# A change to a kernel

A Trainium2 kernel in raw Bass. Each change is traced through the code before it is run; then its result is given, and at the end why.

## The inputs

From the reference program:

~~~python
D_MODEL = 1024
BATCH = 1
SEQ = 128
DEPTH = 2
DEC_BATCH = 1
DEC_SEQ = 512
PAST_LEN = 256
GRID_W = 64
EPS = 1e-6
ROPE_THETA = 10000.0
BLOCK = 128
N_BRANCH = 3
A_HEADS = 8
A_NOPE = 64
A_ROPE = 32
A_QK = A_NOPE + A_ROPE
A_V = 64
Q_LORA = 384
KV_LORA = 256
B_GROUPS = 8
B_WIDTH = 512
B_CHUNK = 128
C_HEADS = 8
C_KV_HEADS = 2
C_GROUP = C_HEADS // C_KV_HEADS
C_HEAD_DIM = 64
WINDOW = 128
P_HEADS = 8
N_KEYS = 128
N_EXPERTS = N_KEYS * N_KEYS
P_QDIM = 256
P_TOPK = 16
TOKEN_BLOCK = 128
IN_SIZES = (Q_LORA, KV_LORA, A_ROPE, 2 * B_WIDTH, C_HEADS * C_HEAD_DIM,
            C_KV_HEADS * C_HEAD_DIM, C_KV_HEADS * C_HEAD_DIM, N_BRANCH * D_MODEL)
IN_DIM = sum(IN_SIZES)
IN_OFFSETS = tuple(sum(IN_SIZES[:i + 1]) for i in range(len(IN_SIZES) - 1))
kernel_name = 'hybrid_diffusion_prefix_trunk_step'
~~~

The reference program's inputs, by name, type and shape:

~~~text
x_prompt: float32 [1, 128, 1024]
x_sample: float32 [1, 512, 1024]
c: float32 [1, 1024]
cache_mla_ckv: float32 [1, 2, 256, 256]
cache_mla_krope: float32 [1, 2, 256, 32]
cache_swa_k: float32 [1, 2, 256, 2, 64]
cache_swa_v: float32 [1, 2, 256, 2, 64]
c_ctx: float32 [1024]
w_mod: float32 [2, 1024, 6144]
b_mod: float32 [2, 6144]
g_attn_norm: float32 [2, 1024]
w_in: float32 [2, 1024, 5536]
g_q_lora: float32 [2, 384]
w_uq: float32 [2, 384, 768]
g_kv_lora: float32 [2, 256]
w_ukv: float32 [2, 256, 1024]
g_qk_a_q: float32 [2, 96]
g_qk_a_k: float32 [2, 96]
w_o_a: float32 [2, 512, 1024]
g_v_b: float32 [2, 512]
w_s_b: float32 [2, 8, 128, 128]
b_s_b: float32 [2, 8, 128]
w_o_b: float32 [2, 512, 1024]
g_qk_c_q: float32 [2, 64]
g_qk_c_k: float32 [2, 64]
sink_c: float32 [2, 8]
w_o_c: float32 [2, 512, 1024]
w_out: float32 [2, 1024, 1024]
g_ffn_norm: float32 [2, 1024]
w_pq: float32 [2, 1024, 2048]
peer_keys: float32 [2, 8, 2, 128, 128]
peer_u: float32 [2, 16384, 1024]
peer_v: float32 [2, 16384, 1024]
~~~

## The kernel

This version passes the check below. Parts that the changes do not touch are left out, as marked.

~~~python
from contextlib import ExitStack
import concourse.bass as bass
from concourse import mybir
ALU = mybir.AluOpType
ACT = mybir.ActivationFunctionType
AX = mybir.AxisListType
F32 = mybir.dt.float32
U32 = mybir.dt.uint32
P = 128
D = 1024
L = 2
NT = 5
NKT = NT + 2
DK = D // P
EPS = 1e-6
H = 8
NOPE, ROPE, AQK = 64, 32, 96
QL, KVL = 384, 256
CD, CKV = 64, 2
TOPK = 16
NEXP = 128 * 128
SLOTS = H * TOPK
NEG = -1e30
LOW = -3.0e38
GELU_A = 0.7978845608028654
GELU_B = 0.044715
GAINS = {}
# ... lines 28 to 31 left out
NG = _at
UNIT = 2048
UNITS = ([(("mod", b, k), 2048) for b in range(12) for k in range(2)]
# ... lines 35 to 46 left out
UNO = {}
# ... lines 48 to 51 left out
WTOTAL = _at
NU = 3
TILES = (0, 1, 2, 3, 4)
CTX = (5, 6)
def key_tiles(t):
    return [0] if t == 0 else [1, 2, 3, 4, 5, 6]
def window_tiles(t):
    return [0] if t == 0 else [5, 6] + [k for k in (t - 1, t, t + 1) if 1 <= k <= 4]
def unit_tiles(t, m):
    return window_tiles(t) if m else key_tiles(t)
# ... lines 62 to 96 left out
def attention(l):
# ... lines 98 to 100 left out
    for u in range(n + 2):
        if u < n:
            s += [("s", l) + units[u]]
        if 1 <= u <= n:
            s += [("PT", l) + units[u - 1]]
        if u % H == 5 and u + 3 < n:
            s += [("qT", l) + units[u + 3][:2]]
        if u >= 2:
            t, m, h = units[u - 2]
            s += [("O", l, t, m, h)]
            if h == H - 1:
                s += [("om", l, t, m)]
            if m == 0 and h == 1 and t:
                s += [("oT", l, t - 1, 0), ("oT", l, t - 1, 1)]
    return s + [("oT", l, NT - 1, 0), ("oT", l, NT - 1, 1), ("rows2", l), ("keys", l), ("g2", l, 0)]
def turn(l, t, u, alone):
    s = [("tk2", l, t, u, j) for j in range(6)]
    return s + ([("tkx", l, t, u), ("tkg", l, t, u)] if alone else [])
def merge(l, gid):
    tiles = GROUPS[gid]
# ... lines 121 to 127 left out
    for j, t in enumerate(tiles):
        s += [("o", l, t, 1), ("n2", l, t)]
        s += [("hT2", l, tiles[j - 1])] if j else []
    return s + [("hT2", l, tiles[-1])]
def route(l, gid, early=None):
    s = []
    for q in range(17):
        s += [("pq", l, gid, q)] if q < 16 else []
        if q:
            s += [("sc", l, gid, q - 1)] + [("tk1", l, gid, q - 1, j) for j in range(len(GROUPS[gid]))]
        if q and q % 4 == 0 and early is not None:
            s += turn(l, early, q // 4 - 1, True)
    return s
def choose(l, t):
    return [i for u in range(4) for i in turn(l, t, u, False)] + [("tkx", l, t, 0), ("tkg", l, t, 0)]
GROUPS = {0: (0, 1, 2), 1: (3, 4)}
LAST_GROUP = max(GROUPS)
GROUP_OF = {t: g for g, ts in GROUPS.items() for t in ts}
def mod_items(l):
    s = []
    for c in range(6):
        s += [("bmod", l, c), ("mod", l, 2 * c), ("mod", l, 2 * c + 1), ("modst", l, c)]
    return s
ETILES = [(l, t) for l in range(L) for t in range(NT)]
def pieces(items):
    s = []
    for i in items:
        n = {"g": 4, "o": 4, "p": 2, "pq": 4}.get(i[0], 1)
        s += [("part", i, j, n) for j in range(n - 1)] + [i]
    return s
def cost(item):
    k = item[0]
    if k == "part":
        k, n = item[1][0], len(GROUPS[item[1][2]]) if item[1][0] == "pq" else 1
    else:
        n = len(GROUPS[item[2]]) if k in ("pq", "sc") else 1
    return {"mod": 7.0, "hT2": 1.2, "g": 1.76, "p": 1.76, "mT": 1.2, "o": 1.76, "pq": .5 * n, "sc": .25 * n,
            "n2": 3.0, "tk2": 1.5, "tk1": 1.0}.get(k, 0.1)
class Line:
    def __init__(self):
        self.points = []
    def put(self, at, items):
        self.points += [(at, i) for i in items]
    def spread(self, a, b, items):
        total = sum(cost(i) for i in items)
        at = 0.0
        for i in items:
            at += cost(i)
            self.points.append((a + (b - a) * at / total, i))
    def slots(self, l):
        n = l * NT * SLOTS
        for s in range(NT * SLOTS):
            self.put(s, [("E", n + s)])
            self.put(s + .4, [("Ea", n + s)])
            self.put(s + LAG, [("Emm", n + s)])
        for t in range(NT):
            end = (t + 1) * SLOTS - 1 + LAG
            self.put(end + .1, [("ea", l, t), ("ex", l, t)])
            after = [("sw", l, t, 0), ("sw", l, t, 1), ("ew", l, t)] + ([("g2", l, 1)] if t == 0 else []) + ([("y", t)] if l == L - 1 else [])
            self.put(end + 2.1, after)
    def items(self):
        return [i for _, i in sorted(self.points, key=lambda p: p[0])]
LAG = 1.6
# ... lines 191 to 211 left out
ITEMS = schedule()
PLACE = {it: i for i, it in enumerate(ITEMS)}
assert len(PLACE) == len(ITEMS)
NUMBER = {}
# ... lines 216 to 219 left out
ONE = ("mod", "kv", "cq", "ukv", "u", "uq", "v", "vm", "qc", "kc", "g", "p", "o", "ckvT", "cqT", "kcT", "sc", "pq", "sw")
PAIR = ("hT1", "hT2", "kaT", "mT", "qT", "s", "PT", "oT")
BANK, BEFORE, ACC_BEFORE = {}, {}, {}
# ... lines 223 to 225 left out
def _take(it, bank, n):
    BANK[it] = 512 * bank
    BEFORE[it] = sorted({h for b in range(bank, bank + n) for h in _held[b]})
    for b in range(bank, bank + n):
        _held[b] = (("om",) + it[1:4] if it[0] == "O" else it,)
        _used[b] = max(PLACE[it], PLACE.get(("part", it, 0, 2), 0), PLACE.get(("part", it, 0, 4), 0))
for _it in ITEMS:
    _k = _it[0]
    if _k == "part" and _it[2] == 0:
        _it, _k = _it[1], _it[1][0]
    elif _it in BANK or _k == "part":
        continue
    if _k == "Emm" and _it[1] % (NT * SLOTS) == 0:
        _open = True
        ACC_BEFORE[_it[1]] = sorted({h for b in range(4) for h in _held[b]})
    elif _k == "ew" and _it[2] == NT - 1:
        _open = False
        for _b in range(4):
# ... lines 244 to 251 left out
HEADS = [it for it in ITEMS if it[0] == "s"]
WIDTH = {"n1": (1, D), "ckvN": (1, KVL), "cqN": (1, QL), "kaN": (H, AQK), "qaN": (H, AQK), "vN": (1, 512), "kcN": (CKV, CD), "qcN": (H, CD)}
STAT = {}
NSTAT = 0
_n = 0
for _it in ITEMS:
    if _it[0] == "sqr":
        if _it[1:] == (_it[1], "n1", 0):
            NSTAT = 0
# ... lines 261 to 263 left out
MERGED_BEFORE = {}
# ... lines 265 to 292 left out
LOADS = []
LOAD_NO = {}
FINAL_ITEM = {}
# ... lines 296 to 303 left out
NEXT_LOADS, SPACE, TURN = {}, [], []
_lying = [None] * NU
_turns = [0] * NU
for _n, _b in enumerate(LOADS):
    _r = min(range(NU), key=lambda r: -1 if _lying[r] is None else PLACE[FINAL_ITEM[_lying[r]]])
    if _lying[_r] is not None:
        NEXT_LOADS.setdefault(FINAL_ITEM[_lying[_r]], []).append(_n)
    _lying[_r] = _b
# ... lines 312 to 314 left out
NSLOT = len(ETILES) * SLOTS
NBUF = 9
BUF = []
# ... lines 318 to 322 left out
SAME, TURN_OF = {}, {}
_at = {}
for _n, _b in enumerate(BUF):
    SAME[_n], _k = _at.get(_b, (None, 0))
    _at[_b] = (_n, _k + 1)
    TURN_OF[_n] = _k + 1
FIRST_IN = {(l, b): min(n for n in range(NSLOT) if BUF[n] == b and ETILES[n // SLOTS][0] == l) for l in range(L) for b in range(NBUF)}
FINAL_IN = {(l, b): max(n for n in range(NSLOT) if BUF[n] == b and ETILES[n // SLOTS][0] == l) for l in range(L) for b in range(NBUF)}
for _e, (_l, _t) in enumerate(ETILES):
    if _e >= 2:
        assert PLACE[("tk2", _l, _t, 0, 0)] > PLACE[("Emm", SLOTS * (_e - 1) - 1)]
    assert PLACE[("tkg", _l, _t, 0)] < PLACE[("E", SLOTS * _e)]
    if _t == 0:
        for _u in range(4):
            assert PLACE[("tkg", _l, _t, _u)] < PLACE[("E", SLOTS * _e + 32 * _u)]
def build(nc, ins, outs):
    with ExitStack() as ctx:
        sb = lambda n, s, d=F32: ctx.enter_context(nc.sbuf_tensor(n, s, d))
        semaphore = lambda n: ctx.enter_context(nc.semaphore(n))
# ... lines 342 to 349 left out
        bs = sb("bs", [P, H])
        cond = sb("cond", [P, DK, 2])
        csig = sb("csig", [P, DK * 2])
        ss = sb("ss", [P, NSTAT])
        rstd = sb("rstd", [P, NSTAT])
# ... lines 355 to 361 left out
        W0, HT0, R0 = NT * 1792, NT * 1792 + NU * UNIT, NT * 1792 + NU * UNIT + NT * D
        arena = sb("arena", [P, R0 + 22928])
        ar = lambda a, n: arena[:, a:a + n]
        at = lambda a, n: ar(R0 + a, n)
        zt = lambda t: ar(1792 * t, 1792)
        wring = [ar(W0 + r * UNIT, UNIT) for r in range(NU)]
        hT = lambda t: ar(HT0 + D * t, D).rearrange("p (k n) -> p k n", k=DK)
        hT_of = lambda ts: ar(HT0 + D * ts[0], D * len(ts)).rearrange("p (t k n) -> p t k n", t=len(ts), k=DK)
        kaT = arena[0:AQK, R0:R0 + 7168].rearrange("p (h t) -> p h t", h=H)
        va = lambda k: at(7168 + 512 * k, 512)
        kcT = arena[0:CD, R0 + 10752:R0 + 12544].rearrange("p (g t) -> p g t", g=CKV)
        vc = lambda k: at(12544 + P * k, P)
        scale1 = [at(12288 + D * c, D) for c in range(2)]
        shift1 = [at(14336 + D * c, D) for c in range(2)]
        grow1 = at(16384, D)
        scr = lambda a, n: at(17408 - 720 + a, n)
        hbuf = lambda t: scr(720 + D * (t % 2), D)
        z0 = lambda t: scr(288 * t, 288)
        kr_ctx = scr(1440, 64)
        ckvT_ctx = scr(1504, 512).rearrange("p (k t) -> p k t", k=2)
        zq = lambda t: scr(2016 + QL * t, QL)
        kbuf = lambda k: scr(3936 + 768 * (k % 2), 768)
        latT = lambda t: scr(5472 + QL * (t % 2), QL)
        vb = lambda t: scr(512 * t, 512)
        kcb = lambda t: scr(2560 + P * t, P)
        modrow = lambda c: arena[0:2, 1792 * (c % 2):1792 * (c % 2) + D]
        otok = scr(0, D)
        pb = lambda j: scr(1024 + 776 * (j % 2), 776)
        ptb = lambda j: scr(2576 + 768 * (j % 2), 768)
        qTb = lambda m: scr(4112 + D * m, D)
        oT = lambda t: zt(t)[:, 0:1536].rearrange("p (k n) -> p k n", k=12)
        merged = lambda t: at(8192 + D * GROUPS[GROUP_OF[t]].index(t), D)
        sg = lambda j: at(11264 + 512 * (j % 2), 512)
        rows2 = [[at((0 if c == 0 else 12288) + D * j, D) for j in range(3)] for c in range(2)]
        keys = at(15360, 2048).rearrange("p (q n) -> p q n", q=16)
        pqb = lambda q: at(17408 + QL * (q % 2), QL)
        scb = lambda q: at(18176 + QL * (q % 2), QL)
        cand = at(18944, 512)
        g2 = at(19456, D)
        cross = at(20480, D)
        diag = [at(21504 + P * r, P) for r in range(4)]
        index = [at(22016 + P * r, P).bitcast(U32) for r in range(2)]
        gate = [at(22272 + P * r, P) for r in range(2)]
        h2 = lambda t: zt(t)[:, 0:D]
        top_v = lambda t: zt(t)[:, 1024:1280]
        top_i = lambda t: zt(t)[:, 1280:1536].bitcast(U32)
        ring = [at(2048 * r, 2048) for r in range(4)] + [front[:, 0:2048], ar(HT0, 2048), ar(HT0 + 2048, 2048), at(8192, 2048), at(10240, 2048)]
        tmpk = [sq[:, 256 * r:256 * (r + 1)] for r in range(2)]
        _e = [R0 + 22528]
        def take(n):
            _e[0] += n
            return arena[:, _e[0] - n:_e[0]]
        i16f = take(64)
        cv = take(32)
        ci = take(32).bitcast(U32)
        cab = take(64).bitcast(U32)
        cabf = take(64)
        sel = take(64)
        esum = take(8)
        dots, gel, wts = (take(16) for _ in range(3))
        assert _e[0] <= R0 + 22928
        ps = ctx.enter_context(nc.psum_tensor("ps", [P, 8, 512], F32))
        acc = [ps[:, 2 * h:2 * h + 2, :].rearrange("p a n -> p (a n)") for h in range(2)]
        fps = ps[:, :, :].rearrange("p a n -> p (a n)")
        def psum(item):
            a = BANK[item]
            return fps[:, a:a + (D if item[0] in PAIR else 512)]
        modd = [nc.dram_tensor(f"mod_rows{l}", [2, 6144], F32, kind="Internal").ap() for l in range(L)]
        full_sem = {k: semaphore(f"full_{k}") for k in ONE + PAIR + ("O",)}
        ready_sem = {k: semaphore(f"ready_{k}") for k in ONE + PAIR + (
            "consts", "ex", "ew", "n1", "ckvN", "cqN", "kaN", "qaN", "vN", "kcN", "qcN", "om", "n2", "tk1", "tk2", "tkx", "tkg", "ea")}
        full = lambda *item: (full_sem[item[0]], NUMBER[item])
        ready = lambda *item: (ready_sem[item[0]], NUMBER[item])
        x_in, const_in, consts_in, cond_in = semaphore("x_in"), semaphore("const_in"), semaphore("consts_in"), semaphore("cond_in")
        cond_sig, cond_ready, const_ready = semaphore("cond_sig"), semaphore("cond_ready"), semaphore("const_ready")
        w_land = [semaphore(f"w_land{b}") for b in range(NU)]
        bmod_in, mod_stored = semaphore("bmod_in"), [semaphore(f"mod_stored{b}") for b in range(2)]
        rows1_in, rows2_in, g2_in = semaphore("rows1_in"), semaphore("rows2_in"), semaphore("g2_in")
        ctx_in, keys_in = semaphore("ctx_in"), semaphore("keys_in")
        sums_ready, mean_ready, root_ready = semaphore("sums_ready"), semaphore("mean_ready"), semaphore("root_ready")
        latents_stored, kv_stored, y_stored = semaphore("latents_stored"), semaphore("kv_stored"), semaphore("y_stored")
        max_ready = semaphore("max_ready")
        ob_ready = semaphore("ob_ready")
        merge_ready = semaphore("merge_ready")
        row_land = [semaphore(f"row_land{b}") for b in range(NBUF)]
        dot_done, masks_in = semaphore("dot_done"), semaphore("masks_in")
        diag_done, slot_used, acc_free = semaphore("diag_done"), semaphore("slot_used"), semaphore("acc_free")
        def block_in(b):
            return wring[SPACE[LOAD_NO[b]]][:, 0:UNO[b[2]][2]]
        def h2_of_slot(n):
            return h2(ETILES[n // SLOTS][1])
        block = ctx.enter_context(nc.Block())
        @block.sync
        def _(sp):
            def load(n):
                l, _, name = LOADS[n]
                _, at, size = UNO[name]
                src = ins["weights"][l:l + 1, at:at + P * size].rearrange("a (p n) -> (a p) n", p=P)
                sp.dma_start(wring[SPACE[n]][:, 0:size], src).then_inc(w_land[SPACE[n]], 16)
            row = lambda name, l: ins[name][l:l + 1]
            to_all = lambda r: r.partition_broadcast(P).rearrange("p a n -> p (a n)")
            for item in ITEMS:
                kind = item[0]
                l = item[1] if len(item) > 1 else None
                if kind == "start":
                    sp.dma_start(cond[:], ins["cond"]).then_inc(cond_in, 16)
                    for n in range(NU):
                        load(n)
                    sp.dma_start(ident[:], ins["ident"]).then_inc(const_in, 16)
                    sp.dma_start(mask, ins["mask"]).then_inc(masks_in, 16)
                    sp.dma_start(rope, ins["rope"]).then_inc(masks_in, 16)
                    for t in range(NT):
                        src = ins["x_prompt"][0] if t == 0 else ins["x_sample"][0, (t - 1) * P:t * P, :]
                        sp.dma_start(x[:, t, :], src).then_inc(x_in, 16)
                elif kind == "consts":
                    if l:
                        sp.wait_ge(slot_used, FINAL_IN[0, 4] + 1)
                        sp.dma_start(mask, ins["mask"]).then_inc(masks_in, 16)
                        sp.dma_start(rope, ins["rope"]).then_inc(masks_in, 16)
                    sp.dma_start(gains, to_all(row("gains", l))).then_inc(consts_in, 16)
                    sp.dma_start(bs[:], row("b_s", l).rearrange("a p n -> (a p) n")).then_inc(consts_in, 16)
                elif kind == "bmod":
                    c = item[2]
                    n = l * 6 + c
                    if n >= 2:
                        sp.wait_ge(mod_stored[n % 2], 16 * (n // 2))
                    if l and c < 2:
                        sp.wait_ge(dot_done, 2 * SLOTS)
                    src = row("b_mod", l)[:, c * D:(c + 1) * D].partition_broadcast(2).rearrange("p a n -> p (a n)")
                    sp.dma_start(modrow(c), src).then_inc(bmod_in, 16)
                elif kind == "modst":
                    c = item[2]
                    sp.wait_ge(*ready("mod", l, 2 * c + 1))
                    sp.dma_start(modd[l][:, c * D:(c + 1) * D], modrow(c)).then_inc(mod_stored[c % 2], 16)
                elif kind == "rows1":
                    for e in range(2):
                        sp.wait_ge(mod_stored[e], 16 * (3 * l + 1))
                    if l:
                        sp.wait_ge(*ready("n2", 0, NT - 1))
                        sp.wait_ge(*full("sc", 0, LAST_GROUP, 15))
                    for dst, k in ((scale1, 1), (shift1, 0)):
                        for c in range(2):
                            sp.dma_start(dst[c], to_all(modd[l][c:c + 1, k * D:(k + 1) * D])).then_inc(rows1_in, 16)
                    sp.dma_start(grow1, to_all(row("g_norm", l)[:, 0:D])).then_inc(rows1_in, 16)
                elif kind == "rows2":
                    for e in range(2):
                        sp.wait_ge(mod_stored[e], 16 * (3 * l + 3))
                    sp.wait_ge(*ready("oT", l, NT - 1, 1))
                    for j, k in enumerate((2, 4, 3)):
                        for c in range(2):
                            sp.dma_start(rows2[c][j], to_all(modd[l][c:c + 1, k * D:(k + 1) * D])).then_inc(rows2_in, 16)
                    sp.dma_start(cross, to_all(row("g_norm", l)[:, D:2 * D])).then_inc(rows2_in, 16)
                elif kind == "g2":
                    c = item[2]
                    if c:
                        sp.wait_ge(*ready("ew", l, 0))
                    sp.dma_start(g2, to_all(modd[l][c:c + 1, 5 * D:6 * D])).then_inc(g2_in, 16)
                elif kind == "outlat":
                    sp.wait_ge(*ready("ckvN", l, 0))
                    sp.dma_start(outs["new_mla_ckv"][0, l], z0(0)[:, 0:KVL]).then_inc(latents_stored, 16)
                    sp.dma_start(outs["new_mla_krope"][0, l], z0(0)[:, KVL:288]).then_inc(latents_stored, 16)
                elif kind == "outkv":
                    sp.wait_ge(*ready("kcN", l, 0))
                    sp.dma_start(outs["new_swa_k"][0, l].rearrange("p g n -> p (g n)"), kcb(0)).then_inc(kv_stored, 16)
                    sp.dma_start(outs["new_swa_v"][0, l].rearrange("p g n -> p (g n)"), vc(0)).then_inc(kv_stored, 16)
                elif kind == "ctx":
                    sp.wait_ge(*ready("hT1", l, NT - 1))
                    sp.dma_start(ckvT_ctx, row("ctx_ckvT", l).rearrange("a p k t -> (a p) k t")).then_inc(ctx_in, 16)
                    sp.dma_start(kr_ctx, row("ctx_kr", l).rearrange("a p n -> (a p) n")).then_inc(ctx_in, 16)
                    sp.dma_start(kcT[:, :, NT * P:], row("ctx_kT", l).rearrange("a p g t -> (a p) g t")).then_inc(ctx_in, 16)
                    sp.dma_start(at(12544 + NT * P, 2 * P).rearrange("p (t n) -> p t n", t=2), row("ctx_v", l).rearrange("a p t n -> (a p) t n")).then_inc(ctx_in, 16)
                elif kind == "keys":
                    sp.dma_start(keys, row("keysT", l).rearrange("a p q n -> (a p) q n")).then_inc(keys_in, 16)
                elif kind == "y":
                    t = item[1]
# ... lines 537 to 546 left out
        def _(pool):
# ... lines 548 to 550 left out
            for item in ITEMS:
                if item[0] == "sqr":
                    number, a = STAT[item[1:]]
                    cols, width = WIDTH[item[2]]
                    pool.wait_ge(sums_ready, number)
                    nc.gpsimd.tensor_scalar(ss[:, a:a + cols], ss[:, a:a + cols], 1.0 / width, EPS, ALU.mult, ALU.add).then_inc(mean_ready, 1)
                    pool.wait_ge(mean_ready, number)
                    nc.gpsimd.tensor_tensor(rstd[:, a:a + cols], ss[:, a:a + cols], mhalf[:].to_broadcast([P, cols]), ALU.pow).then_inc(root_ready, 1)
                elif item[0] == "qT" and item[2:] == (0, 0):
                    l = item[1]
                    for n in range(l * NT * SLOTS, (l + 1) * NT * SLOTS):
                        t, slot = n // SLOTS % NT, n % SLOTS
                        if slot % 32 == 0:
                            pool.wait_ge(*ready("tk2", l, t, slot // 32, 5))
                        if n == FIRST_IN[l, BUF[n]] and BUF[n] == 4:
                            pool.wait_ge(*ready("oT", l, NT - 1, 1))
                        if SAME[n] is not None:
                            pool.wait_ge(slot_used, SAME[n] + 1)
                        if n == FIRST_IN[l, BUF[n]] and BUF[n] == 5:
                            pool.wait_ge(*full("pq", l, GROUP_OF[1], 15))
                        if n == FIRST_IN[l, BUF[n]] and BUF[n] in (6, 7, 8):
                            pool.wait_ge(*full("pq", l, LAST_GROUP, 15))
                        pool.indirect_dma_start(
                            out=ring[BUF[n]], out_offset=None, in_=ins["experts"],
                            in_offset=bass.IndirectOffsetOnAxis(ap=index[n // SLOTS % 2][:, slot:slot + 1], axis=0)
                        ).then_inc(row_land[BUF[n]], 16)
        @block.tensor
        def _(pe):
            MM = nc.tensor.matmul
            TR = nc.tensor.transpose
            landed = set()
            def weight(b):
                if b not in landed:
                    landed.add(b)
                    n = LOAD_NO[b]
                    pe.wait_ge(w_land[SPACE[n]], 16 * TURN[n])
                return block_in(b)
            def project(dst, lhs, blocks, cols, steps):
                for k in steps:
                    w = weight(blocks[k // 4]).rearrange("p (k n) -> p k n", k=4)
                    last = MM(dst[:, 0:cols], lhs[:, k, :], w[:, k % 4, :], start=k == 0, stop=k == DK - 1)
                return last
            pe.wait_ge(cond_ready, 1)
            for item in ITEMS:
                if item[0] == "part":
                    _, item, piece, count = item
                else:
                    count = {"g": 4, "o": 4, "p": 2, "pq": 4}.get(item[0], 1) if (("part", item, 0, 2) in PLACE or ("part", item, 0, 4) in PLACE) else 1
                    piece = count - 1
                kind = item[0]
                l = item[1] if len(item) > 1 else None
                if item in BANK:
                    if piece == 0:
                        for before in BEFORE[item]:
                            pe.wait_ge(*ready(*before))
                    dst = psum(item)
                done = lambda op: op.then_inc(full_sem[kind], 1) if piece == count - 1 else op
                steps = lambda n: range(piece * n // count, (piece + 1) * n // count)
                blocks = blocks_of(item)
                if kind == "mod":
                    for k in range(DK):
                        w = weight(blocks[k // 4]).rearrange("p (k n) -> p k n", k=4)
                        last = MM(dst[0:2, :], cond[:, k, :], w[:, k % 4, :], start=k == 0, stop=k == DK - 1)
                    done(last)
                elif kind == "hT1":
                    t = item[2]
                    if t == 0 and l == 0:
                        pe.wait_ge(const_in, 16)
                    pe.wait_ge(*ready("n1", l, t))
                    for k in range(DK):
                        last = TR(dst[:, k * P:(k + 1) * P], hbuf(t)[:, k * P:(k + 1) * P], ident[:])
                    done(last)
                elif kind == "hT2":
                    t = item[2]
                    pe.wait_ge(*ready("n2", l, t))
                    for k in range(DK):
                        last = TR(dst[:, k * P:(k + 1) * P], h2(t)[:, k * P:(k + 1) * P], ident[:])
                    done(last)
                elif kind in ("kv", "cq", "u", "v", "qc", "kc"):
                    t = item[2]
                    if kind == "kv":
                        pe.wait_ge(*ready("hT1", l, t))
                    cols = {"kv": 288, "cq": QL, "kc": 256}.get(kind, 512)
                    done(project(dst, hT(t), blocks, cols, steps(DK)))
                elif kind == "ckvT":
                    t = item[2]
# ... lines 637 to 640 left out
                elif kind == "ukv":
                    k0, half = item[2:]
                    if k0 in CTX:
                        pe.wait_ge(ctx_in, 64 * (l + 1))
# ... lines 645 to 649 left out
                    for k in range(2):
                        last = MM(dst, src[:, k, :], w[:, k, half * 512:(half + 1) * 512], start=k == 0, stop=k == 1)
                    done(last)
                elif kind == "kaT":
# ... lines 654 to 664 left out
                elif kind == "uq":
                    t, half = item[2:]
                    pe.wait_ge(*ready("cqT", l, t))
                    w = weight(blocks[0]).rearrange("p (k n) -> p k n", k=3)
                    for k in range(3):
                        last = MM(dst[:, 0:384], latT(t)[:, k * P:(k + 1) * P], w[:, k, :], start=k == 0, stop=k == 2)
                    done(last)
                elif kind == "vm":
# ... lines 673 to 675 left out
                    for g in range(H):
                        last = MM(dst[:, g * 64:(g + 1) * 64], w[:, g, :], vb(t)[:, g * 64:(g + 1) * 64], start=True, stop=True)
                    done(last)
                elif kind == "kcT":
# ... lines 680 to 695 left out
                elif kind == "s":
# ... lines 697 to 712 left out
                    while c < len(ks):
                        n = 1
                        while c + n < len(ks) and ks[c + n] == ks[c] + n and (c + n) % 4:
                            n += 1
                        masks = [(c + d, int(ks[c + d] > t)) for d in range(n) if m and t and ks[c + d] < 5 and ks[c + d] != t]
                        last = MM(dst[:, c * P:(c + n) * P], q, run[:, g, ks[c] * P:(ks[c] + n) * P], start=True, stop=not masks)
                        for e, (pos, side) in enumerate(masks):
                            last = MM(dst[:, pos * P:(pos + 1) * P], ident[:], mask[:, side, :], start=False, stop=e == len(masks) - 1)
                        c += n
                    if m:
# ... lines 723 to 821 left out
        def _(act):
            A = nc.scalar.activation
            act.wait_ge(cond_in, 16)
            A(csig[:], cond[:].rearrange("p k s -> p (k s)"), ACT.Tanh, scale=0.5).then_inc(cond_sig, 1)
            for item in ITEMS:
                kind = item[0]
# ... lines 828 to 926 left out
                elif kind == "ex":
                    t = item[2]
                    e = l * NT + t
                    act.wait_ge(slot_used, SLOTS * (e + 1))
                    if e:
                        act.wait_ge(*full("sw", *ETILES[e - 1], 1))
                    A(cross[0:64, :], acc[1][0:64, :], ACT.Copy)
                    out(A(cross[64:128, :], acc[0][64:128, :], ACT.Copy))
                elif kind == "Ea":
                    n = item[1]
                    c, s = n % 16, n % SLOTS
                    act.wait_ge(dot_done, n + 1)
                    A(gel[:, c:c + 1], dots[:, c:c + 1], ACT.Gelu_apprx_tanh)
                    act.drain()
                    A(wts[:, c:c + 1], gel[:, c:c + 1], ACT.Copy, scale=gate[n // SLOTS % 2][:, s:s + 1])
                    act.drain()
                    if n >= 4:
# ... lines 944 to 946 left out
        def _(dve):
            V = nc.vector
            TT, TS, STT = V.tensor_tensor, V.tensor_scalar, V.scalar_tensor_tensor
            V.memset(iota[:], 0.0)
            dve.drain()
            for w in (1, 2, 4, 8):
                TS(iota[:, w:2 * w], iota[:, 0:w], float(w), None, ALU.add)
                dve.drain()
            dve.wait_ge(cond_sig, 1)
            cflat = cond[:].rearrange("p k s -> p (k s)")
            STT(csig[:], csig[:], 1.0, cflat, ALU.add, ALU.mult)
            dve.drain()
            TS(cflat, csig[:], 0.5, None, ALU.mult).then_inc(cond_ready, 1)
            def gain(name, heads):
                a, n = GAINS[name]
                return gains[:, a:a + n].unsqueeze(1).to_broadcast([P, heads, n])
            def root():
                a, y, t = s1[:], r1[:], t1[:]
                TS(a, a, 1.0 / D, EPS, ALU.mult, ALU.add)
                dve.drain()
                TS(t.bitcast(U32), a.bitcast(U32), 1, None, ALU.logical_shift_right)
                dve.drain()
                TS(y.bitcast(U32), t.bitcast(U32), -1.0, 1597463007.0, ALU.mult, ALU.add)
                dve.drain()
                for _ in range(3):
                    STT(t, y, y, a, ALU.mult, ALU.mult)
                    dve.drain()
                    TS(t, t, -0.5, 1.5, ALU.mult, ALU.add)
                    dve.drain()
                    TT(y, y, t, ALU.mult)
                    dve.drain()
            def head_norm(src3, heads, n, gname, r):
                TT(src3, src3, r.unsqueeze(2).to_broadcast([P, heads, n]), ALU.mult)
                dve.drain()
                TT(src3, src3, gain(gname, heads), ALU.mult)
                dve.drain()
            def rotate(src3, heads, half, tile, at):
                c = rope[:, tile - 1, at:at + half].unsqueeze(1).to_broadcast([P, heads, half])
                s = rope[:, tile - 1, at + half:at + 2 * half].unsqueeze(1).to_broadcast([P, heads, half])
                a, b = src3[:, :, 0:half], src3[:, :, half:2 * half]
                t = sq[:, 0:2 * heads * half].rearrange("p (e h n) -> p e h n", e=2, h=heads)
                TT(t[:, 0], a, s, ALU.mult)
                TT(t[:, 1], b, s, ALU.mult)
# ... lines 990 to 993 left out
                TT(a, a, t[:, 1], ALU.subtract)
                TT(b, b, t[:, 0], ALU.add)
                dve.drain()
            def top16(vals, inds, src, tmp):
                V.max(vals[:, 0:8], src)
                dve.drain()
                V.max_index(inds[:, 0:8], vals[:, 0:8], src)
                V.match_replace(tmp, vals[:, 0:8], src, LOW)
                dve.drain()
                V.max(vals[:, 8:16], tmp)
                dve.drain()
                V.max_index(inds[:, 8:16], vals[:, 8:16], tmp)
            heads_of = lambda a, h: a.rearrange("p (h n) -> p h n", h=h)
            wide = [P, 2, 16, 16]
            c4 = cand.rearrange("p (h a b) -> p h a b", h=2, a=16)
            cv3 = cv.rearrange("p (h k) -> p h k", h=2)
            for item in ITEMS:
                kind = item[0]
                l = item[1] if len(item) > 1 else None
                done = lambda op: op.then_inc(ready_sem[kind], 1)
                if kind == "start":
                    dve.wait_ge(const_in, 16)
                    dve.wait_ge(masks_in, 32)
                elif kind == "consts":
                    dve.wait_ge(consts_in, 32 * (l + 1))
                    dve.wait_ge(masks_in, 32 * (l + 1))
                    for name, d in (("qa", AQK), ("qc", CD)):
                        a, n = GAINS[name]
                        last = TS(gains[:, a:a + n], gains[:, a:a + n], float(d) ** -0.5, None, ALU.mult)
                    done(last)
                    dve.drain()
                elif kind == "mod":
                    b = item[2]
                    c = b // 2
                    if b % 2 == 0:
                        dve.wait_ge(bmod_in, 16 * (6 * l + c + 1))
                    dve.wait_ge(*full(*item))
                    row = modrow(c)[:, b % 2 * 512:(b % 2 + 1) * 512]
                    if c == 2:
                        TT(row, psum(item)[0:2, :], row, ALU.add)
                        dve.drain()
                        done(TS(row, row, 0.5, None, ALU.mult))
                    else:
                        done(TT(row, psum(item)[0:2, :], row, ALU.add))
                elif kind == "sqr":
                    what, t = item[2:]
                    a = STAT[item[1:]][1]
                    heads, width = WIDTH[what]
                    if what == "n1":
                        src = x[:, t, :]
                        if (l, t) == (0, 0):
                            dve.wait_ge(x_in, 16 * NT)
                    elif what == "ckvN":
                        dve.wait_ge(*ready("kv", l, t))
                        src = z0(t)[:, 0:KVL]
                    elif what == "cqN":
                        dve.wait_ge(*ready("cq", l, t))
                        src = zq(t)
                    elif what == "vN":
                        dve.wait_ge(*ready("v", l, t))
                        src = vb(t)
                    elif what == "kaN":
                        src = heads_of(kbuf(t), H)
                        if t == CTX[0]:
                            dve.wait_ge(ctx_in, 64 * (l + 1))
# ... lines 1059 to 1071 left out
                    if heads == 1:
                        V.tensor_tensor_reduce(out=sq[:, 0:width], in0=src, in1=src, scale=1.0, scalar=0.0,
                                               op0=ALU.mult, op1=ALU.add, accum_out=ss[:, a:a + 1]).then_inc(sums_ready, 1)
                    else:
                        w3 = heads_of(sq[:, 0:heads * width], heads)
                        TT(w3, src, src, ALU.mult)
                        dve.drain()
                        V.tensor_reduce(ss[:, a:a + heads], w3, AX.X, ALU.add).then_inc(sums_ready, 1)
                    dve.drain()
                elif kind in WIDTH:
# ... lines 1082 to 1084 left out
                    r = rstd[:, a:a + heads]
                    if kind == "n1" and t == 0:
                        dve.wait_ge(rows1_in, 80 * (l + 1))
                        for c in range(2):
                            STT(scale1[c], scale1[c], 1.0, grow1, ALU.add, ALU.mult)
                        dve.drain()
                    dve.wait_ge(root_ready, number)
                    if kind == "n1":
# ... lines 1093 to 1095 left out
                        dve.drain()
                        done(TT(hbuf(t), hbuf(t), shift1[min(t, 1)], ALU.add))
                        dve.drain()
                    elif kind in ("ckvN", "cqN", "vN"):
# ... lines 1100 to 1127 left out
                elif kind == "vm":
                    t = item[2]
                    dve.wait_ge(*ready("u", l, t))
                    dve.wait_ge(*full(*item))
                    done(TT(heads_of(sq[:, 0:512], H), heads_of(psum(item), H), bs[:].unsqueeze(2).to_broadcast([P, H, 64]), ALU.add))
                    dve.drain()
                    TT(zt(t)[:, 0:512], zt(t)[:, 0:512], sq[:, 0:512], ALU.mult).then_inc(ob_ready, 1)
                    dve.drain()
                elif kind == "s":
# ... lines 1137 to 1139 left out
                    dve.wait_ge(*full(*item))
                    V.tensor_reduce(negm[:, c:c + 1], psum(item)[:, 0:n], AX.X, ALU.max, negate=True).then_inc(max_ready, 1)
                elif kind == "om":
                    t, m = item[2:]
# ... lines 1144 to 1153 left out
                elif kind == "p":
# ... lines 1155 to 1166 left out
                    else:
                        done(STT(sq[:, 0:512], sg(j), 1.0, psum(item), ALU.add, ALU.mult))
                        dve.drain()
                        TT(m, m, sq[:, 0:512], ALU.add).then_inc(merge_ready, 1)
                        dve.drain()
                elif kind == "o":
# ... lines 1173 to 1200 left out
                elif kind == "tk2":
# ... lines 1202 to 1204 left out
                    if j == 0:
                        if u == 0 and e0 >= 2:
                            dve.wait_ge(slot_used, SLOTS * (e0 - 1))
                        v4 = top_v(t)[:, u * 64:(u + 1) * 64].rearrange("p (h e k) -> p h e k", h=2, e=2)
                        TT(c4, v4[:, :, 0, :].unsqueeze(3).to_broadcast(wide), v4[:, :, 1, :].unsqueeze(2).to_broadcast(wide), ALU.add)
# ... lines 1210 to 1246 left out
                elif kind == "E":
                    n = item[1]
                    dve.wait_ge(row_land[BUF[n]], 16 * TURN_OF[n])
                    V.tensor_tensor_reduce(out=sq[:], in0=ring[BUF[n]][:, 0:D], in1=h2_of_slot(n), scale=1.0, scalar=0.0,
                                           op0=ALU.mult, op1=ALU.add, accum_out=dots[:, n % 16:n % 16 + 1]).then_inc(dot_done, 1)
                    dve.drain()
                elif kind == "ea":
                    t = item[2]
                    e = l * NT + t
                    dve.wait_ge(slot_used, SLOTS * (e + 1))
                    if t < 2:
                        dve.wait_ge(g2_in, 16 * (2 * l + t + 1))
# ... lines 1259 to 1263 left out
                elif kind == "ew":
                    t = item[2]
                    for c in range(2):
                        half = slice(c * 512, (c + 1) * 512)
                        dve.wait_ge(*full("sw", l, t, c))
                        TT(sq[:, half], psum(("sw", l, t, c)), g2[:, half], ALU.mult).then_inc(ready_sem["sw"], 1)
                    dve.drain()
                    done(TT(x[:, t, :], x[:, t, :], sq[:], ALU.add))
# ... lines 1272 to 1318 left out
    cond = np.concatenate([a["c_ctx"][None], a["c"]], axis=0)
# ... lines 1320 to 1327 left out
    row, col = (pos // 64).astype(np.float32), (pos % 64).astype(np.float32)
# ... lines 1329 to 1336 left out
_OUTS = {
# ... lines 1338 to 1340 left out
def kernel(**inputs):
    import concourse.bacc as _bacc
    from concourse.bass_utils import run_bass_kernel_spmd as _run
    nc = _bacc.Bacc("TRN2", target_bir_lowering=False, num_devices=1)
    arrays = lay_out(inputs)
    ins = {n: nc.dram_tensor(f"in_{n}", v.shape, mybir.dt.from_np(v.dtype), kind="ExternalInput").ap() for n, v in arrays.items()}
    outs = {n: nc.dram_tensor(f"out_{n}", s, F32, kind="ExternalOutput").ap() for n, s in _OUTS.items()}
    build(nc, ins, outs)
    r = _run(nc, [{f"in_{n}": v for n, v in arrays.items()}], core_ids=[0])
    return tuple(r.results[0][f"out_{n}"] for n in _OUTS)
~~~

## The check

Each version is built for the chip and then run in the instruction-level simulator with its race detector on. The run must end, and the outputs must be finite and agree with the reference within bounds. A version can fail by a data race, a semaphore race, a deadlock, NaN or inf, wrong values, a read of memory that it has not written, or a refusal by the build. The simulator fills memory that was never written with NaN and refuses most reads of bytes that still belong to an earlier tile.

## Change 1, to the kernel above

~~~diff
--- before.py
+++ after.py
@@ -146,7 +146,8 @@
 def mod_items(l):
     s = []
     for c in range(6):
-        s += [("bmod", l, c), ("mod", l, 2 * c), ("mod", l, 2 * c + 1), ("modst", l, c)]
+        s += [("bmod", l)] if c == 0 else []
+        s += [("mod", l, 2 * c), ("mod", l, 2 * c + 1)] + ([("modst", l, (c - 1) // 4)] if c in (1, 5) else [])
     return s
 ETILES = [(l, t) for l in range(L) for t in range(NT)]
 def pieces(items):
@@ -384,7 +385,7 @@
         latT = lambda t: scr(5472 + QL * (t % 2), QL)
         vb = lambda t: scr(512 * t, 512)
         kcb = lambda t: scr(2560 + P * t, P)
-        modrow = lambda c: arena[0:2, 1792 * (c % 2):1792 * (c % 2) + D]
+        modrow = lambda c, g: arena[32 * g:32 * g + 2, 256 * c:256 * (c + 1)]
         otok = scr(0, D)
         pb = lambda j: scr(1024 + 776 * (j % 2), 776)
         ptb = lambda j: scr(2576 + 768 * (j % 2), 768)
@@ -435,7 +436,7 @@
         x_in, const_in, consts_in, cond_in = semaphore("x_in"), semaphore("const_in"), semaphore("consts_in"), semaphore("cond_in")
         cond_sig, cond_ready, const_ready = semaphore("cond_sig"), semaphore("cond_ready"), semaphore("const_ready")
         w_land = [semaphore(f"w_land{b}") for b in range(NU)]
-        bmod_in, mod_stored = semaphore("bmod_in"), [semaphore(f"mod_stored{b}") for b in range(2)]
+        bmod_in, mod_stored = semaphore("bmod_in"), semaphore("mod_stored")
         rows1_in, rows2_in, g2_in = semaphore("rows1_in"), semaphore("rows2_in"), semaphore("g2_in")
         ctx_in, keys_in = semaphore("ctx_in"), semaphore("keys_in")
         sums_ready, mean_ready, root_ready = semaphore("sums_ready"), semaphore("mean_ready"), semaphore("root_ready")
@@ -481,21 +482,22 @@
                     sp.dma_start(gains, to_all(row("gains", l))).then_inc(consts_in, 16)
                     sp.dma_start(bs[:], row("b_s", l).rearrange("a p n -> (a p) n")).then_inc(consts_in, 16)
                 elif kind == "bmod":
-                    c = item[2]
-                    n = l * 6 + c
-                    if n >= 2:
-                        sp.wait_ge(mod_stored[n % 2], 16 * (n // 2))
-                    if l and c < 2:
-                        sp.wait_ge(dot_done, 2 * SLOTS)
-                    src = row("b_mod", l)[:, c * D:(c + 1) * D].partition_broadcast(2).rearrange("p a n -> p (a n)")
-                    sp.dma_start(modrow(c), src).then_inc(bmod_in, 16)
+                    if l:
+                        sp.wait_ge(mod_stored, 128)
+                        sp.wait_ge(*ready("tkg", l - 1, 1, 0))
+                        sp.wait_ge(dot_done, SLOTS)
+                    for g in range(4):
+                        src = row("b_mod", l).rearrange("a (n g j) -> a n g j", g=4, j=P)[:, :, g, :].partition_broadcast(2).rearrange("p a n j -> p (a n) j")
+                        sp.dma_start(arena[32 * g:32 * g + 2, 0:1536].rearrange("p (n j) -> p n j", j=P), src).then_inc(bmod_in, 16)
                 elif kind == "modst":
-                    c = item[2]
-                    sp.wait_ge(*ready("mod", l, 2 * c + 1))
-                    sp.dma_start(modd[l][:, c * D:(c + 1) * D], modrow(c)).then_inc(mod_stored[c % 2], 16)
+                    half = item[2]
+                    a, b = ((0, 2), (2, 6))[half]
+                    sp.wait_ge(*ready("mod", l, 2 * b - 1))
+                    for g in range(4):
+                        dst = modd[l][:, a * D:b * D].rearrange("p (n g j) -> p n g j", g=4, j=P)[:, :, g, :]
+                        sp.dma_start(dst, arena[32 * g:32 * g + 2, 256 * a:256 * b].rearrange("p (n j) -> p n j", j=P)).then_inc(mod_stored, 16)
                 elif kind == "rows1":
-                    for e in range(2):
-                        sp.wait_ge(mod_stored[e], 16 * (3 * l + 1))
+                    sp.wait_ge(mod_stored, 64 * (2 * l + 1))
                     if l:
                         sp.wait_ge(*ready("n2", 0, NT - 1))
                         sp.wait_ge(*full("sc", 0, LAST_GROUP, 15))
@@ -504,8 +506,7 @@
                             sp.dma_start(dst[c], to_all(modd[l][c:c + 1, k * D:(k + 1) * D])).then_inc(rows1_in, 16)
                     sp.dma_start(grow1, to_all(row("g_norm", l)[:, 0:D])).then_inc(rows1_in, 16)
                 elif kind == "rows2":
-                    for e in range(2):
-                        sp.wait_ge(mod_stored[e], 16 * (3 * l + 3))
+                    sp.wait_ge(mod_stored, 64 * (2 * l + 2))
                     sp.wait_ge(*ready("oT", l, NT - 1, 1))
                     for j, k in enumerate((2, 4, 3)):
                         for c in range(2):
@@ -610,7 +611,8 @@
                 if kind == "mod":
                     for k in range(DK):
                         w = weight(blocks[k // 4]).rearrange("p (k n) -> p k n", k=4)
-                        last = MM(dst[0:2, :], cond[:, k, :], w[:, k % 4, :], start=k == 0, stop=k == DK - 1)
+                        for g in range(4):
+                            last = MM(dst[32 * g:32 * g + 2, 0:P], cond[:, k, :], w[:, k % 4, g * P:(g + 1) * P], start=k == 0, stop=k == DK - 1)
                     done(last)
                 elif kind == "hT1":
                     t = item[2]
@@ -1025,16 +1027,18 @@
                 elif kind == "mod":
                     b = item[2]
                     c = b // 2
-                    if b % 2 == 0:
-                        dve.wait_ge(bmod_in, 16 * (6 * l + c + 1))
+                    if b == 0:
+                        dve.wait_ge(bmod_in, 64 * (l + 1))
                     dve.wait_ge(*full(*item))
-                    row = modrow(c)[:, b % 2 * 512:(b % 2 + 1) * 512]
+                    for g in range(4):
+                        row = modrow(c, g)[:, b % 2 * P:(b % 2 + 1) * P]
+                        last = TT(row, psum(item)[32 * g:32 * g + 2, 0:P], row, ALU.add)
                     if c == 2:
-                        TT(row, psum(item)[0:2, :], row, ALU.add)
-                        dve.drain()
-                        done(TS(row, row, 0.5, None, ALU.mult))
-                    else:
-                        done(TT(row, psum(item)[0:2, :], row, ALU.add))
+                        dve.drain()
+                        for g in range(4):
+                            row = modrow(c, g)[:, b % 2 * P:(b % 2 + 1) * P]
+                            last = TS(row, row, 0.5, None, ALU.mult)
+                    done(last)
                 elif kind == "sqr":
                     what, t = item[2:]
                     a = STAT[item[1:]][1]
~~~

### Trace

1. The hunks, in order.
- `mod_items`: one `("bmod", l)` per layer, twelve `mod`, and `("modst", l, 0)` after c=1, `("modst", l, 1)` after c=5.
- `modrow(c, g)`: partitions 32g to 32g+1, arena columns 256c to 256c+255.
- `mod_stored`: one semaphore in place of two.
- `bmod`: four DMAs per layer, new waits. `modst`: four DMAs per half.
- `rows1`, `rows2`: thresholds 64(2l+1) and 64(2l+2).
- PE `mod`: four column groups of 128 in one bank.
- DVE `mod`: four adds per item, for c=2 also four scalings.

2. Item bookkeeping. c=0 gives bmod, mod 0, mod 1; c=1 gives mod 2, mod 3, modst 0 because (1-1)//4=0; c=5 ends with mod 10, mod 11, modst 1. All tuples are distinct, so `len(PLACE) == len(ITEMS)` can hold. The printed consumers of `bmod` no longer read `item[2]`. `modst` reads it as the half. How `schedule` places the list is left out.

3. Load indices. Item b covers model columns 512b to 512b+511; group g takes 512b+128g+j. The source `"a (n g j) -> a n g j"` of 6144 gives n=12, g=4, j=128, and slicing g leaves [1,12,128]. The broadcast gives [2,1,12,128], then `"p a n j -> p (a n) j"` gives [2,12,128]; a has size one and its stride 6144 equals 12 times 512, so the merge is regular. The destination puts n at column 128n. For b=0 that is 0; for b=5, `modrow(2, g)` starts at 512 and adds 128, giving 640 = 128·5; for b=11, 1280+128=1408 = 128·11. The layout agrees, ending at 1536.

4. Store indices. Half 0 has (a,b)=(0,2): destination columns 0 to 2047, n=4, source columns 0 to 511, also n=4. Half 1 has (2,6): 4096 columns, n=8, source 512 to 1535, n=8. Shapes are [2,4,128] and [2,8,128] on both sides. The waits are `ready("mod", l, 3)` and `ready("mod", l, 11)`, the last items of each half.

5. Does the matmul break an accumulation rule? For each k the four g write `dst[32 * g:32 * g + 2, 0:P]`, interleaved. With k=0 every g has start=True while the other groups are open. The Trainium skill's PSUM page says a first matmul clears bits in the bank over only the 32-partition quadrants it writes, and that groups in different quadrants are independent. The start partitions 0, 32, 64, 96 are distinct quadrants, and the TensorE page allows those column positions. Row tile is the same for all (K=128), so the row-tile collision does not arise. The stationary operand is [128,2], the moving operand `w[:, k % 4, g*P:(g+1)*P]` is [128,128]. The k=7, g=3 matmul carries the increment, and matmuls complete in program order, so the DVE read after `full` sees all four.

6. The DVE operands: one PSUM input at partition 32g, one SBUF input at 32g, output at 32g; one SBUF tensor input only, so no two-input quadrant hazard. Each add stays within columns 0:128 of the bank, all written by step 5. For c=2 the adds precede `dve.drain()`, then the four scalings read the sums. One increment per item remains, through `done(last)` on the last operation, so `NUMBER` stays right and the bank is released after the fourth read on the FIFO engine.

7. Bias arrival. `dve.wait_ge(bmod_in, 64 * (l + 1))` at b=0: layer 0 has four DMAs, 64; layer 1 reaches 128. Both are totals over everything issued at that point, since bmod(1) follows. DVE order covers b=1 to 11.

8. Reuse of the arena in layer 1. Columns 0:1536 are all within `zt(0)`: h2(0) at 0:1024, top_v(0) at 1024:1280, top_i(0) at 1280:1536. Columns 1024:1536 were not touched by the old rows. Can the bias overwrite live lists? `dot_done >= SLOTS` means E(0..127) have finished, the last users of h2(0) through `h2_of_slot`. The asserts put `tkg(l,0,u)` before E(32u), and the new wait on `tkg(0,1,0)` adds that tile 1's choice has been reached. The old area in `zt(1)` is no longer used, which is why 256 drops to 128. The layer-0 rows are protected by `mod_stored >= 128`, the full total of eight DMAs.

9. Deadlock? Old bmod(1,0) needed dot_done 256; the new one needs 128 and `tkg(0,1,0)`. The assert has `PLACE[tkg(l,1,0)] < PLACE[E(128)]`, which is before E(255). A place that could meet the old wait can meet the new ones. The chosen `tkg` item exists, since the same assert indexes it.

10. Is `rows1` exact? It waits 64 for l=0 and 192 for l=1, meaning all of half 0. The old code held each store back through bmod's wait on the parity semaphore two stores earlier; that chain is gone. If `modst(l,1)` is issued before `rows1(l)`, its increments could fill 192 in place of half 0's, and the DMA page says DMAs are not ordered on completion. If `rows1` stands between the two halves, only half 0 has been issued and 64(2l+1) is the total. The half cut after c=1 covers columns 0:2048, exactly k=0 and 1 that `rows1` reads. The deciding order is in `schedule`, which is left out, so this stays a possible fault and not a shown one.

11. `rows2` waits 128 and 256, exact totals: bmod(1) cannot pass before 128, and layer 1's stores come after it. It reads k=2, 4, 3; g2's first load (k=5) follows it in `attention`'s list, so half 1 has landed. DRAM reads are covered.

12. Later writers of `zt(0)` against half 1's source read. No printed wait outside SP names `mod_stored`, in either version; in the old one the c=4 row also lay in `zt(0)` until its last store. The new last store waits for mod 11, as the old c=5 store did in `zt(1)`. The lines that write `zt(0)` first are left out, so no overlap can be shown.

13. Weighing. Shapes, columns, counts and quadrants agree. The riskiest new access is the bias load over top_v(0) and top_i(0), closed by `ready("tkg", l - 1, 1, 0)` with `dot_done >= SLOTS`. The residual risk is the shared `mod_stored` at `rows1`, a semaphore race if half 1 is issued earlier. The printed lines point to a pass as the forecast.

Verdict before the run: it passes the check (chance of passing: 70 in 100).

### Result

The version failed with a semaphore race.

~~~text
SemaphoreRace: SP (I-129) waits for semaphore $184 mod_stored >= 64, which can be met by SP (I-87) (incremented it to 16), SP (I-88) (incremented it to 32), SP (I-89) (incremented it to 48), SP (I-90) (incremented it to 64) and also by SP (I-124) (incremented it to 80), SP (I-125) (incremented it to 96), SP (I-126) (incremented it to 112), SP (I-127) (incremented it to 128): on hardware the wait may pass after either.
~~~

## Trying a fix

Step 10 of the trace found this as a possible fault, and the message settles the order. I-87 to I-90 are half 0's stores, I-124 to I-127 half 1's, and I-129 is `rows1` waiting `mod_stored >= 64`. A repair has to count the halves apart; raising the threshold could wait for stores placed later in layer 1.

~~~diff
--- before.py
+++ after.py
@@ -437,5 +437,5 @@
         cond_sig, cond_ready, const_ready = semaphore("cond_sig"), semaphore("cond_ready"), semaphore("const_ready")
         w_land = [semaphore(f"w_land{b}") for b in range(NU)]
-        bmod_in, mod_stored = semaphore("bmod_in"), semaphore("mod_stored")
+        bmod_in, mod_stored = semaphore("bmod_in"), [semaphore(f"mod_stored{b}") for b in range(2)]
         rows1_in, rows2_in, g2_in = semaphore("rows1_in"), semaphore("rows2_in"), semaphore("g2_in")
         ctx_in, keys_in = semaphore("ctx_in"), semaphore("keys_in")
@@ -484,5 +484,6 @@
                 elif kind == "bmod":
                     if l:
-                        sp.wait_ge(mod_stored, 128)
+                        for e in range(2):
+                            sp.wait_ge(mod_stored[e], 64)
                         sp.wait_ge(*ready("tkg", l - 1, 1, 0))
                         sp.wait_ge(dot_done, SLOTS)
@@ -496,7 +497,7 @@
                     for g in range(4):
                         dst = modd[l][:, a * D:b * D].rearrange("p (n g j) -> p n g j", g=4, j=P)[:, :, g, :]
-                        sp.dma_start(dst, arena[32 * g:32 * g + 2, 256 * a:256 * b].rearrange("p (n j) -> p n j", j=P)).then_inc(mod_stored, 16)
+                        sp.dma_start(dst, arena[32 * g:32 * g + 2, 256 * a:256 * b].rearrange("p (n j) -> p n j", j=P)).then_inc(mod_stored[half], 16)
                 elif kind == "rows1":
-                    sp.wait_ge(mod_stored, 64 * (2 * l + 1))
+                    sp.wait_ge(mod_stored[0], 64 * (l + 1))
                     if l:
                         sp.wait_ge(*ready("n2", 0, NT - 1))
@@ -507,5 +508,5 @@
                     sp.dma_start(grow1, to_all(row("g_norm", l)[:, 0:D])).then_inc(rows1_in, 16)
                 elif kind == "rows2":
-                    sp.wait_ge(mod_stored, 64 * (2 * l + 2))
+                    sp.wait_ge(mod_stored[1], 64 * (l + 1))
                     sp.wait_ge(*ready("oT", l, NT - 1, 1))
                     for j, k in enumerate((2, 4, 3)):
~~~

Each half gets four increments of 16 per layer, so 64 and 128 are exact totals. Layer 1's stores follow `bmod`, which waits for 64 on both semaphores, so none can fill a layer 0 count. `rows2` reads only half 1's columns. The semaphore count returns to the original's. The remaining risk is a hidden overlap in `zt(0)`, where `rows1` no longer depends on half 1's completion, or a fault in the bias load of layer 1. Chance of passing: 77 in 100.

The patched version passed the check.

The run confirms that counting the halves apart removes the race; the patched version was not run on a chip. The patch cures the fault and keeps the change. The forecast's "has to count the halves apart" is too strong: a wait for `64 * (2 * l + 1)` on the shared semaphore before half 1's stores would also order their increments after those that `rows1` counts. That a higher threshold could wait for later stores in layer 1 is a guess at `schedule`. The forecast's "no longer depends" is false: the failing 64 did not require half 1 either. No other printed semaphore needs mending.

## Why change 1 failed

The rule is on the DMA page of the Trainium skill: with two DMAs in flight on one semaphore, early engine completions of the later one can fill the count, and one queue does not order completions. Before the change, `bmod` waited for `16 * (n // 2)` on its parity, so a later store came after the increments that `rows1` counts, which is safe.

A chip could be harmed: `rows1` could fetch rows of `modd[l]` not yet landed.

The trace in hindsight. Step 10 had the fault in hand and let it go: "this stays a possible fault and not a shown one". Printed code bore on it. The old `rows1` threshold, `16 * (3 * l + 1)` on both parities, asked only for c=0 and c=1 of its layer, and step 10 itself saw that the `bmod` chain which made this safe was gone. `mod_items` emits both halves in one list, and no printed line of the change places `rows1` between them. A threshold below the total, with nothing printed to hold the later stores back, made a semaphore race the better forecast, although the order itself stands in `schedule`, which is left out.

The same step's "meaning all of half 0" is false for layer 0: by the message, half 1's increments can also meet 64. Step 13 then ranked the bias load as the riskiest new access and still forecast a pass; its "Shapes, columns, counts and quadrants agree" is false for the count at `rows1`. The bias load's waits on `tkg` and `dot_done` are unchanged in the patched version, which passed; its wait for all of layer 0's stores is only split over the two semaphores. Step 11's totals hold: for `rows2` 128 is everything issued in layer 0.

To carry over. When several DMAs increment one semaphore, check every wait for less than the final total: an increment that the wait does not count can meet it, unless it is ordered after that wait or after the increments that the wait counts. A wait on something else, as half 1's on `ready("mod", l, 11)`, is not enough unless it gives one of these orders.
